# A change to a kernel

A Trainium2 kernel in Tile. Each change is traced through the code before it is run; then its result is given, and at the end why.

## The inputs

From the reference program:

~~~python
D_MODEL = 1024
BATCH = 1
SEQ = 128
DEPTH = 2
DEC_BATCH = 1
DEC_SEQ = 512
PAST_LEN = 256
GRID_W = 64
D_FF = 2816
N_MOD = 9
NORM_EPS = 1e-6
CHUNK = 128
D_SSM = 256
SSM_HEADS = 4
SSM_HEAD_DIM = 64
SSM_STATE = 128
SSM_GROUPS = 2
SSM_CONV = 3
SSM_CONV_CH = D_SSM + 2 * SSM_GROUPS * SSM_STATE
SSM_IN = D_SSM + SSM_CONV_CH + 2 * SSM_HEADS
D_HY = 256
HY_ORDER = 2
HY_CONV = 3
HY_BANDS = 16
HY_EMB = 1 + 2 * HY_BANDS
HY_HIDDEN = 64
HY_FAST_DECAY = 0.3
HY_SLOW_DECAY = 1.5
HY_TARGET = 1e-2
HY_IN = (HY_ORDER + 1) * D_HY
HY_FILT = 2 * HY_ORDER * D_HY
D_RET = 256
RET_HEADS = 4
RET_HEAD_DIM = 64
RET_IN = 4 * D_RET
ATT_HEADS = 4
ATT_KV_HEADS = 2
HEAD_DIM = 64
D_ATT = ATT_HEADS * HEAD_DIM
ATT_IN = D_ATT + 2 * ATT_KV_HEADS * HEAD_DIM
WINDOW = 128
ATT_BLOCK = 128
ROPE_BASE = 10000.0
D_MIX = D_SSM + D_HY + D_RET + D_ATT
D_IN = SSM_IN + HY_IN + RET_IN + ATT_IN
kernel_name = 'hybrid_ssd_hyena_retention_swa_prefix_trunk'
~~~

The reference program's inputs, by name, type and shape:

~~~text
x_prompt: float32 [1, 128, 1024]
x_sample: float32 [1, 512, 1024]
cache_k: float32 [1, 2, 256, 2, 64]
cache_v: float32 [1, 2, 256, 2, 64]
state_ssd: float32 [1, 2, 2, 4, 128, 64]
state_ret: float32 [1, 2, 2, 4, 64, 64]
c: float32 [1, 1024]
c_ctx: float32 [1024]
w_mod: float32 [2, 1024, 9216]
b_mod: float32 [2, 9216]
norm_w: float32 [2, 3, 1024]
ffn_w_in: float32 [2, 2, 1024, 5632]
ffn_w_out: float32 [2, 2, 2816, 1024]
mix_w_in: float32 [2, 1024, 3336]
mix_w_out: float32 [2, 1024, 1024]
ssd_conv_w: float32 [2, 3, 768]
ssd_conv_b: float32 [2, 768]
ssd_dt_bias: float32 [2, 2, 4]
ssd_a_log: float32 [2, 2, 4]
ssd_d: float32 [2, 4]
ssd_norm_w: float32 [2, 256]
hy_conv_w: float32 [2, 3, 768]
hy_conv_b: float32 [2, 768]
hy_w1: float32 [2, 33, 64]
hy_b1: float32 [2, 64]
hy_w2: float32 [2, 64, 64]
hy_b2: float32 [2, 64]
hy_w3: float32 [2, 64, 1024]
hy_freq: float32 [2, 64]
hy_bias: float32 [2, 2, 256]
ret_decay_logit: float32 [2, 2, 4]
ret_gn_w: float32 [2, 256]
attn_q_norm: float32 [2, 64]
attn_k_norm: float32 [2, 64]
attn_sink: float32 [2, 4]
~~~

## The kernel

This version passes the check below. Parts that the changes do not touch are left out, as marked.

~~~python
import math
from contextlib import ExitStack, contextmanager
import numpy as np
import concourse.bass as bass
import concourse.tile as tile
from concourse import mybir
from concourse.masks import make_identity
F32 = mybir.dt.float32
F32R = mybir.dt.float32r
AF = mybir.ActivationFunctionType
ALU = mybir.AluOpType
AX = mybir.AxisListType
PSUM = bass.MemoryType.PSUM
ADD, SUB, MUL, MAX, MIN, POW = ALU.add, ALU.subtract, ALU.mult, ALU.max, ALU.min, ALU.pow
NL = 2
# ... lines 16 to 22 stand in the diff
class PCols:
    def __init__(self):
        self.n = 0
        for name, w in (
            ("norm_w", 24), ("b_mod", 72), ("ssd_cw", 18), ("ssd_cb", 6), ("hy_cw", 18), ("hy_cb", 6),
            ("ssd_nw", 2), ("gn_w", 2), ("dt_bias", 1), ("hy_b1", 1), ("hy_b2", 1), ("hy_fr", 1),
            ("a_log", 8), ("d_skip", 4), ("sink", 4), ("dlog", 8), ("dlog2", 4),
        ):
            setattr(self, name, slice(self.n, self.n + w))
# ... lines 32 to 36 left out
class Trunk:
    def __init__(self, ctx, tc, I, O, tap=None):
        self.ctx, self.tc, self.nc, self.I, self.O = ctx, tc, tc.nc, I, O
        self.tap = tap or (lambda name, ap: None)
    def tt(self, out, a, b, op):
        self.nc.vector.tensor_tensor(out, a, b, op=op)
    def ts(self, out, a, s1, op0, s2=None, op1=None):
        if s2 is None:
            self.nc.vector.tensor_scalar(out, a, s1, None, op0=op0)
        else:
            self.nc.vector.tensor_scalar(out, a, s1, s2, op0=op0, op1=op1)
    def stt(self, out, a, s, b, op0, op1):
        self.nc.vector.scalar_tensor_tensor(out, a, s, b, op0=op0, op1=op1)
    def act(self, out, in_, f, **k):
# ... lines 51 to 71 stand in the diff
        n = int(np.prod(shape))
        t = t[:, :n]
        if len(shape) == 2:
            t = t.rearrange("p (a b) -> p a b", a=shape[0])
        elif len(shape) == 3:
            t = t.rearrange("p (a b c) -> p a b c", a=shape[0], b=shape[1])
        elif len(shape) == 4:
            t = t.rearrange("p (a b c d) -> p a b c d", a=shape[0], b=shape[1], c=shape[2])
        return t
    def small(self, shape, tag, bufs=2, dt=F32):
        return self.sp.tile(shape, dt, tag=tag, name=tag, bufs=bufs)
    def rsqrt(self, out, in_, scale):
        n = in_.shape[0]
        w = int(np.prod(in_.shape[1:]))
        v = self.small([128, 8], "rsq", bufs=4)
        self.ts(v[:n, :w], in_, scale, MUL, EPS, ADD)
        self.nc.gpsimd.tensor_tensor(out, v[:n, :w], self.mhalf[:n, :w], op=POW)
    def setup(self):
        tc, nc, ctx, I = self.tc, self.nc, self.ctx, self.I
        pool = lambda name, bufs=1, **k: ctx.enter_context(tc.tile_pool(name=name, bufs=bufs, **k))
        self.cp = cp = pool("const")
        self.sp = pool("small", 2)
# ... lines 94 to 100 stand in the diff
        self.ones = cp.tile([128, 128], F32, name="ones")
        nc.gpsimd.memset(self.ones, 1.0)
        self.mhalf = cp.tile([128, 8], F32, name="mhalf")
        nc.gpsimd.memset(self.mhalf, -0.5)
        self.sel = cp.tile([128, 2], F32, name="sel")
        self.dma(self.sel, I["sel"])
        cond = cp.tile([128, 8, 2], F32, name="cond")
        self.dma(cond, I["cond"])
        self.cs = cp.tile([128, 8, 32], F32, name="cs")
        nc.gpsimd.memset(self.cs, 0.0)
        self.act(self.cs[:, :, 0:2], cond, AF.Silu)
        self.par = []
        for li in range(NL):
            t = cp.tile([128, PC.n], F32, name=f"par{li}")
# ... lines 115 to 122 stand in the diff
    def ring(self, name, n=640, dt=F32):
        return self.ringp.tile([128, n], dt, tag="ring", name=name)
    def xnew(self):
        t = [self.ring(f"x{m}") for m in range(8)]
        self.x = [[t[m][:, 320 * g : 320 * g + 320] for g in range(2)] for m in range(8)]
    def xload(self, src, behind=False):
        for g in range(2):
            for m in range(8):
                i = self.nc.sync.dma_start(out=self.x[m][g], in_=src[m, :, g * 320 : (g + 1) * 320])
                if behind:
                    self.tc.keep_in_program_order(i)
    def xspill(self, li, g):
        if g == 0:
# ... lines 136 to 143 stand in the diff
        self.dma(self.amask, I["amask"])
        self.rope = cp.tile([128, 2, 4, 64], F32, name="rope")
        self.dma(self.rope, I["rope"])
        self.lag = cp.tile([128, 2, 128], F32, name="lag")
        self.dma(self.lag, I["lag"])
        self.ramp = cp.tile([128, 4], F32, name="ramp")
        self.dma(self.ramp, I["ramp"])
    @contextmanager
    def tmp(self):
        with self.tc.tile_pool(name="tmp", bufs=2, side="right", reuse_waits="tile") as self.tp:
            yield
    def modulation_start(self, li, idx, pool, blocks=range(4)):
        pm = self.par[li]
        for cb in blocks:
            cb += 4 * idx
            ps = self.mx(256)
            for kh in range(2):
                raw = pool.tile([128, 1024], F32, tag="wms", name="wms", bufs=WMS)
                self.dma(raw, self.I["wmod"][cb, kh])
                for kt in range(4):
                    self.mm(ps[32 * kt : 32 * kt + 32, :], self.cs[:, kh * 4 + kt, :],
                            raw[:, kt * 256 : (kt + 1) * 256], start=kh == 0, stop=kh == 1)
            row = pool.tile([128, 256], F32, tag="modrow", name="modrow", bufs=2)
            self.acopy(row, ps)
            p2 = self.mx(2, 2)
            for i in range(2):
                self.mm(p2[:, i, :], row[:, i * 128 : (i + 1) * 128], self.sel)
            b = pm[:, PC.b_mod][:, 2 * cb : 2 * cb + 2]
            self.tt(self.mod[li][:, 2 * cb : 2 * cb + 2, :], p2, b.unsqueeze(2).to_broadcast([128, 2, 2]), ADD)
            self.mod_finish(li, idx, 2 * cb - 8 * idx, 2)
    def mod_finish(self, li, idx, first, count):
        pm = self.par[li]
        m = self.mod[li][:, 8 * idx + first : 8 * idx + first + count, :]
        n, what = divmod(idx, 3)
        if what == 1:
            nw = pm[:, PC.norm_w][:, 8 * n + first : 8 * n + first + count].unsqueeze(2).to_broadcast([128, count, 2])
            self.stt(self.sc[li][:, n, first : first + count], m, 1.0, nw, ADD, MUL)
        elif what == 2:
            self.ts(self.gate[li][:, n, first : first + count], m, 1.0 if n == 1 else 0.5, MUL)
    def condb_start(self, pool):
        cb = pool.tile([128, 2, 1024], F32, name="condb", bufs=1)
        for j in range(4):
            row = self.ring("condrow")[:1, :512]
            self.dma(row, self.I["condr"][j : j + 1])
            ps = self.mx(512)
            self.mm(ps, self.ones[0:1, :], row)
            self.act(cb[:, j // 2, 512 * (j % 2) : 512 * (j % 2) + 512], ps, AF.Silu)
        return cb
    def modulation(self, todo, pool, tiles=range(8), bufs=2, pin=False, cb=None):
        nc = self.nc
        if cb is None:
            cb = pool.tile([128, 2, 1024], F32, name="condb", bufs=1)
            self.dma(cb, self.I["condb"])
            self.act(cb, cb, AF.Silu)
        for li, idx in todo:
            for mt in tiles:
                mt += 8 * idx
                raw = pool.tile([128, 1024], F32, tag="wm", name="wm", bufs=bufs)
                self.dma(raw, self.I["wmodT"][li, mt])
                for st in range(2):
                    junk = pool.tile([128, 1024], mybir.dt.bfloat16, tag="wmj", name="wmj", bufs=1)
                    i = self.modpiece(junk, raw, cb[:, st], self.mod[li][:, mt, st : st + 1])
                    if pin:
                        self.tc.keep_in_program_order(i)
                        if st == 0:
                            yield
                self.tt(self.mod[li][:, mt], self.mod[li][:, mt],
# ... lines 211 to 215 left out
                yield
    def modpiece(self, junk, raw, cb, out):
        return self.nc.vector.tensor_tensor_reduce(junk, raw, cb, 1.0, 0.0, op0=MUL, op1=ADD, accum_out=out)
    def norm_stats(self, g, adder, pin):
        s = self.tp.tile([128, 320], F32, tag="nsum", name="nsum", bufs=2)
        for m in range(8):
            if m == 0:
                self.act(s, self.x[m][g], AF.Square)
            else:
                sq = self.tp.tile([128, 320], F32, tag="nt", name="nsq", bufs=2)
                self.act(sq, self.x[m][g], AF.Square)
                adder.tensor_tensor(s, s, sq, op=ADD)
        ps = self.mx(8)
        for j in range(5):
            i = self.mm(ps[:64, j : j + 1], s[:, 64 * j : 64 * j + 64], self.ones[:, 0:1])
            if pin:
# ... lines 232 to 266 stand in the diff
            self.mm(ps, wh, h, start=k == 0, stop=False)
# ... lines 268 to 351 stand in the diff
        self.ts(a, ps, b, ADD, fr, MUL)
        magic = 12582912.0
        self.ts(k, a, 1.0 / (2.0 * math.pi), MUL, magic, ADD)
        self.ts(k, k, magic, SUB)
        for c in TWO_PI:
            self.stt(a, k, -c, a, MUL, ADD)
        self.ts(a, a, 3.1415925, MIN, -3.1415925, MAX)
        self.act(a, a, AF.Sin)
    def load_tables(self, pool, names=("fe", "fo", "ie")):
        I = self.I
# ... lines 362 to 369 left out
    def filters(self, layers):
        nc, I = self.nc, self.I
        out = {}
        with self.tc.tile_pool(name="filt", bufs=1, reuse_waits="tile") as p:
# ... lines 374 to 384 left out
            for li in layers:
# ... lines 386 to 390 left out
                for L, f0 in ((512, 128), (128, 0)):
                    ps = self.mx(L)
                    self.mm(ps[:64], W1[li], feats[:, f0 : f0 + L])
# ... lines 394 to 396 left out
                    self.mm(ps[:64], W2[li], h1[:64])
# ... lines 398 to 401 left out
                    nt = L // 128
                    for o in range(2):
                        w3 = p.tile([65, 512], F32, tag="w3", name="w3", bufs=1)
                        self.dma(w3, I["hy_w3"][li, o])
                        S = [p.tile([128, 4, 256], F32, tag=f"pm{j}", name=f"pm{j}")[:, :nt] for j in range(2)]
                        for t in range(nt):
                            if L == 512:
                                e, i = divmod(t, 2)
# ... lines 410 to 413 left out
                            self.mm(ps.rearrange("p a b -> p (a b)"), tok, w3)
                            hw = p.tile([128, 2, 256], F32, tag="hw", name="hw", bufs=1)
                            wt = win[:, t if L == 512 else 4]
                            self.tt(hw, ps, wt.unsqueeze(1).to_broadcast([128, 2, 256]), MUL)
                            if t == 0:
                                nc.vector.memset(hw[0:1, 1], 0.0)
                            self.tt(S[0][:, t], hw[:, 0], hw[:, 1], ADD)
                            self.tt(S[1][:, t], hw[:, 0], hw[:, 1], SUB)
                        if L == 512:
                            for c in range(2):
                                for kt in range(2):
                                    kout = p.tile([128, 2, 256], F32, tag="kout", name="kout")
                                    ps = self.mx(2, 256)
                                    for eo, tb in ((0, tab["fe"]), (1, tab["fo"])):
                                        for i in range(2):
                                            self.mm(ps[:, eo], tb[:, c, i, kt * 128 : (kt + 1) * 128], S[c][:, eo * 2 + i],
                                                    start=i == 0, stop=i == 1)
                                    ev = p.tile([128, 256], F32, tag="kev", name="kev", bufs=1)
                                    self.act(ev, ps[:, 0], AF.Copy, scale=1.0 / 512)
                                    self.stt(kout[:, 0], ps[:, 1], 1.0 / 512, ev, MUL, ADD)
                                    if c == 0:
                                        self.stt(kout[:, 1], ps[:, 1], -1.0 / 512, ev, MUL, ADD)
                                    else:
                                        self.stt(kout[:, 1], ps[:, 1], 1.0 / 512, ev, MUL, SUB)
                                    for hc in range(2):
                                        self.dma(ks[o, hc, :, c, :, kt], kout[:, :, hc * 128 : hc * 128 + 128])
                        else:
                            ps = self.mx(2, 256)
                            for c in range(2):
                                self.mm(ps[:, c], tab["c"][:, c], S[c][:, 0])
                            kco = p.tile([128, 2, 256], F32, tag="kout", name="kco")
# ... lines 445 to 461 stand in the diff
        w = self.wload(self.I["mixin"][li, i], 1024)
# ... lines 463 to 471 stand in the diff
        if ncw < CACT[silu]:
            self.act(o, pad[:, 1:642], AF.Identity, scale=W(1), bias=pm[:, cb][:, ncw : ncw + 1])
        else:
            self.ts(o, pad[:, 1:642], W(1), MUL, pm[:, cb][:, ncw : ncw + 1], ADD)
        self.stt(o, pad[:, 0:641], W(0), o, MUL, ADD)
        self.stt(o, pad[:, 2:643], W(2), o, MUL, ADD)
        if silu:
            self.act(o, o, AF.Silu)
        return u
    def hyena(self, li, U, ks, kc):
        nc = self.nc
        Y = U[2]
        with self.tc.tile_pool(name="hy", bufs=1, side=SIDES["hy"], reuse_waits="tile") as p:
            tab = self.load_tables(p)
            for o in range(2):
# ... lines 487 to 490 left out
                self.acopy(vt, pt.rearrange("p a b -> p (a b)"))
# ... lines 492 to 494 left out
                for c in range(2):
                    self.mm(pf[:, c], tab["c"][:, c], vt)
                y = p.tile([128, 2, 256], F32, tag="A", name="cy")
                t = p.tile([128, 2, 256], F32, tag="B", name="ct")
                self.tt(t, pf, kk, MUL)
                self.tt(y[:, 0], t[:, 0], t[:, 1], SUB)
# ... lines 501 to 504 left out
                for h in range(2):
                    for c in range(2):
                        self.mm(pi[:, h], y[:, c, h * 128 : h * 128 + 128], tab["c"][:, 2 + c], start=c == 0, stop=c == 1)
# ... lines 508 to 510 left out
            for o in range(2):
                for h in range(2):
                    src = U[o][h][:, 129:641].rearrange("p (s two) -> p two s", two=2)
                    pt = self.mx(4, 128)
                    for e in range(2):
                        for i in range(2):
                            self.tr(pt[:, 2 * e + i], src[:, e, 128 * i : 128 * i + 128])
                    vt = p.tile([128, 4, 128], F32, tag="vt", name="vt", bufs=2)
                    self.acopy(vt, pt)
# ... lines 520 to 522 left out
                    for c in range(2):
                        pf = self.mx(2, 2, 128)
                        for eo, tb in ((0, tab["fe"]), (1, tab["fo"])):
                            for kt in range(2):
                                for i in range(2):
                                    self.mm(pf[:, eo, kt], tb[:, c, i, kt * 128 : (kt + 1) * 128], vt[:, 2 * eo + i],
# ... lines 529 to 538 left out
                    a = p.tile([128, 2, 2, 128], F32, tag="A", name="A", bufs=1)
                    b = p.tile([128, 2, 2, 128], F32, tag="B", name="B", bufs=1)
# ... lines 541 to 573 left out
    def ssd(self, li, UZ, UX, UB, UC, dtw):
        nc, I, O, pm = self.nc, self.I, self.O, self.par[li]
        Y = UZ
        with self.tc.tile_pool(name="ssd", bufs=1, side=SIDES["ssd"], reuse_waits="tile") as p:
# ... lines 578 to 584 left out
            raw = sm([128, 40], "raw")
# ... lines 586 to 653 left out
            def out1(c):
# ... lines 655 to 658 left out
                EE = []
# ... lines 660 to 672 left out
                M = EE[0]
# ... lines 674 to 715 left out
            st = {}
# ... lines 717 to 722 left out
    def retention(self, li, UQ, UK, UV, UG):
        nc, I, O, pm = self.nc, self.I, self.O, self.par[li]
        Y = UG
        with self.tc.tile_pool(name="ret", bufs=1, side=SIDES["ret"], reuse_waits="tile") as p:
# ... lines 727 to 779 left out
            def out1(c):
                o = 128 * c
                M = sm([128, 2, 2, 128], "M", 2)
# ... lines 783 to 828 left out
            st = {}
# ... lines 830 to 835 left out
    def attention(self, li, UQ, UK, UV):
        nc, I, O, pm = self.nc, self.I, self.O, self.par[li]
        Y = UQ
        with self.tc.tile_pool(name="att", bufs=1, side=SIDES["att"], reuse_waits="tile") as p:
# ... lines 840 to 888 left out
            def scores(c):
# ... lines 890 to 894 left out
                lo, hi = 128 * blocks[0][0], 128 * blocks[-1][0] + 128
                h1 = min(hi, 512)
                mx = self.small([128, 4], "amx")
                sums = self.small([128, 4], "asum", 3)
                mx2 = self.small([128, 4], "amx2")
                sc = [sm([128, 640], "sc", SCB) for h in range(4)]
                for h in range(4):
# ... lines 902 to 915 left out
                    if hi > 512:
                        right = self.mx(128)
# ... lines 918 to 920 left out
                if hi > 512:
                    self.tt(mx, mx, mx2, MAX)
                self.tt(mx, mx, pm[:, PC.sink], MAX)
                neg = self.small([128, 4], "aneg")
                self.ts(neg, mx, -1.0, MUL)
                es = self.small([128, 4], "aes")
                self.tt(es, pm[:, PC.sink], neg, ADD)
                for h in range(4):
                    self.act(sc[h][:, lo:hi], sc[h][:, lo:hi], AF.Exp, bias=neg[:, h : h + 1], accum_out=sums[:, h : h + 1])
                self.act(es, es, AF.Exp)
                self.tt(sums, sums, es, ADD)
                nc.vector.reciprocal(sums, sums)
                return sc, sums, blocks
            def values(c, sc, sums, blocks):
# ... lines 935 to 938 left out
                for h in range(4):
                    kv = h // 2
                    pT = sm([128, 5, 128], "pT", 2)
                    p1 = self.mx(n1, 128)
                    for i in range(n1):
                        b = blocks[i][0]
                        self.tr(p1[:, i], sc[h][:, 128 * b : 128 * b + 128])
                    if h % 2:
                        self.acopy(pT[:, 0:n1], p1)
                    else:
                        nc.vector.tensor_copy(pT[:, 0:n1], p1)
                    if nb > 4:
                        p2 = self.mx(128)
                        b = blocks[4][0]
                        self.tr(p2, sc[h][:, 128 * b : 128 * b + 128])
                        self.acopy(pT[:, 4], p2)
                    for i, (_, src) in enumerate(blocks):
                        v = UV[:, 128 * src : 128 * src + 128] if src >= 0 else cv[:, -1 - src]
                        self.mm(po[:, h], pT[:, i], v[:, 64 * kv : 64 * kv + 64], start=i == 0, stop=i == nb - 1)
                ov = sm([128, 4, 64], "o", 2)
                self.tt(ov, po, sums.unsqueeze(2).to_broadcast([128, 4, 64]), MUL)
# ... lines 960 to 963 left out
                for h in range(2):
                    self.acopy(Y[h][:, o : o + 128], pt[:, h])
# ... lines 966 to 970 left out
            prev = None
            for c in range(5):
                st = scores(c)
                if prev is not None:
                    values(c - 1, *prev)
                prev = st
# ... lines 977 to 982 stand in the diff
        hy = [[self.conv_unit(li, 2 * j + h, PC.hy_cw, PC.hy_cb, 2 * j + h, False) for h in range(2)] for j in range(3)]
        if FPOS[li] == 3:
            kern.update(self.filters([li]))
        YH = self.hyena(li, hy, *kern[li])
        Y = list(YH)
        for name in ORDER:
            if name == "ssd":
                UZ = [self.mix_unit(li, 6 + h, AF.Silu) for h in range(2)]
# ... lines 991 to 1000 stand in the diff
                ur = [self.mix_unit(li, 14 + j, AF.Silu if j >= 6 else AF.Identity) for j in range(8)]
                y = self.retention(li, ur[0:2], ur[2:4], ur[4:6], ur[6:8])
            else:
                ua = [self.mix_unit(li, 22 + j) for j in range(4)]
                y = self.attention(li, ua[0:2], ua[2], ua[3])
# ... lines 1006 to 1011 stand in the diff
                for a, b, st in GCOLS[g]:
                    o = 320 * g + a + (off if st else 0)
                    src = Y[k][:, o : o + b - a]
                    self.acopy(self.hh[k][g][:, a:b], src)
                    self.tt(self.hl[k][g][:, a:b], src, self.hh[k][g][:, a:b].bitcast(F32), SUB)
        self.xnew()
        self.xload(self.xd, XB)
        for part, ks in enumerate(MPARTS[:-1]):
            for k in ks:
                split(k)
            nk = len(ks)
            per = max(1, 8 // nk)
            for b in range(8 // per):
                hi, lo = self.wload(I[f"mixout{part}"][li, b], per * nk * 128)
                for m in range(per):
                    for g in range(2):
                        ps = self.mmp.tile([128, 512], F32, tag="mm", name="mm")[:, :320]
                        self.mm3(ps, [(hi[:, j * 128 : (j + 1) * 128], lo[:, j * 128 : (j + 1) * 128],
                                       self.hh[k][g], self.hl[k][g]) for j, k in enumerate(ks, m * nk)])
                        self.accumulate(li, 1, per * b + m, g, ps)
        for k in MPARTS[-1]:
            split(k)
        with self.tmp():
            ws = [self.wload(I[f"mixout{len(MPARTS) - 1}"][li, b], 1024) for b in range(2)]
            for g in range(2):
                for m in range(8):
                    if g and m == NPOS:
                        next(done, None)
                    ps = self.mmp.tile([128, 512], F32, tag="mm", name="mm")[:, :320]
                    parts = []
                    for k in range(2):
                        b, j = divmod(m * 2 + k, 8)
                        parts.append((ws[b][0][:, j * 128 : (j + 1) * 128], ws[b][1][:, j * 128 : (j + 1) * 128],
                                      self.hh[6 + k][g], self.hl[6 + k][g]))
                    self.mm3(ps, parts)
                    self.accumulate(li, 1, m, g, ps)
                if g:
                    next(done, None)
                done = after_group(g)
                next(done, None)
            next(done, None)
# ... lines 1053 to 1055 left out
    def run(self):
        self.setup()
        with self.tc.tile_pool(name="start", bufs=2, side="right", reuse_waits="tile") as p, self.tmp():
# ... lines 1059 to 1061 left out
            norms = [self.norm(0, 0, g, nc.vector, True) for g in range(2)]
            scale = self.modulation([(0, 1)], p, tiles=range(4, 8), bufs=SMB, cb=cb)
            shift = self.modulation([(0, 0)], p, tiles=range(2 * SPE, 8), bufs=SMB, cb=cb)
            for j in range(2 + SPE):
                self.modulation_start(0, 1 if j < 2 else 0, p, range(j % 2, j % 2 + 1) if j < 4 else range(j - 2, j - 1))
                for gen in (scale, scale) if j < 2 else (shift,):
                    next(gen, None)
                for g in range(2):
                    if j == SORD[g] or j == SORD[2 + g]:
# ... lines 1071 to 1103 stand in the diff
            self.mix(li, kern, n2)
            for m in range(8):
                for g in range(2):
                    self.tap(f"x2_{li}_{m}_{g}", self.x[m][g])
            if li + 1 < NL:
# ... lines 1109 to 1114 stand in the diff
MPARTS = (0, 1, 2, 3, 4, 5), (6, 7)
FPOS = (0, 0)
# ... lines 1117 to 1124 stand in the diff
RATES = 1.5, 1.0, 1.0, 1.0
# ... lines 1126 to 1139 stand in the diff
    c = np.ascontiguousarray
    r = {}
    x = np.concatenate([a["x_prompt"][0], a["x_sample"][0]], axis=0)
    r["xT"] = c(x.T.reshape(8, 128, 640))
    cond = np.stack([a["c_ctx"], a["c"][0]], axis=0)
# ... lines 1145 to 1151 left out
    r["ffnin"] = c(w.transpose(0, 1, 5, 4, 3, 2, 6).reshape(NL, 2, 44, 128, 1024))
    w = a["ffn_w_out"].reshape(NL, 2, 22, 128, 8, 128).transpose(0, 1, 4, 3, 2, 5)
    r["ffnoutA"] = c(w[:, :, :, :, :KMAIN].reshape(NL, 2, 8, 128, KMAIN * 128))
    w = w[:, :, :, :, KMAIN:].transpose(0, 1, 2, 4, 3, 5).reshape(NL, 2, 3, 8, 128, 128)
    r["ffnoutB"] = c(w.transpose(0, 1, 2, 4, 3, 5).reshape(NL, 2, 3, 128, 1024))
# ... lines 1157 to 1164 left out
    first = {"ssd": 0, "ret": 512, "att": 768}
    rows = np.concatenate([np.arange(256, 512)] + [np.arange(first[n], first[n] + 256) for n in ORDER])
    w = a["mix_w_out"][:, rows, :].reshape(NL, 8, 128, 8, 128)
    for part, ks in enumerate(MPARTS):
# ... lines 1169 to 1213 left out
    up = (i[:, None] <= i[None, :]).astype(f)
    r["tri"] = c(np.stack([up, up.T], axis=1))
    left = np.where(i[None, :] >= i[:, None], 0, NEG).astype(f)
    right = np.where(i[None, :] <= i[:, None], 0, NEG).astype(f)
# ... lines 1218 to 1252 left out
    ws = wins[1].reshape(256, 2, 256).transpose(1, 0, 2).reshape(4, 128, 256)
# ... lines 1254 to 1259 left out
def build(tc, I, O, tap=None):
    with ExitStack() as ctx:
        Trunk(ctx, tc, I, O, tap).run()
def kernel(**inputs):
# ... lines 1264 to 1267 left out
    I = {k: nc.dram_tensor(f"in_{k}", v.shape, mybir.dt.from_np(v.dtype), kind="ExternalInput").ap()
# ... lines 1269 to 1278 left out
~~~

## The check

Each version is built for the chip and then run in the instruction-level simulator with its race detector on. The run must end, and the outputs must be finite and agree with the reference within bounds. A version can fail by a data race, a semaphore race, a deadlock, NaN or inf, wrong values, a read of memory that it has not written, or a refusal by the build. The simulator fills memory that was never written with NaN and refuses most reads of bytes that still belong to an earlier tile. Tile gives a tile its slot at its first write; tiles of one tag take their slots in the order in which the code first writes them, while other ready work may be reordered; a deadlock over slots is found when the kernel is built. The race detector takes semaphore waits and drains, with what follows from them, as order. Queue order serves between TensorE's matmuls and transposes, except in the row-tile case below; on another engine it does not order a compute instruction's write after an earlier compute instruction's read, whatever the distance. It also counts as data races, when nothing orders them, two engines on one PSUM bank and 32-partition quadrant, reads included; two matmuls from different row tiles of one tiling mode into one bank and quadrant; and two Pool instructions in which different Q7 cores both read or both write the same 16 partitions, the cores being counted from each operand's start partition. A wait on an engine's compute instruction covers its earlier compute instructions. Most reads of SBUF or PSUM bytes last written under another tensor's name are refused, padding included.

## Change 1, to the kernel above

~~~diff
--- before.py
+++ after.py
@@ -16,7 +16,7 @@
 EPS = 1e-6
 NEG = -1.0e30
 GCOLS = ((0, 128, 0), (128, 320, 1)), ((0, 320, 1),)
-FFN_CHUNKS = (6, 5, 4, 4, 3)
+FFN_CHUNKS = (4, 4, 4, 4, 3, 3)
 KMAIN = 19
 def coff(c):
     return 0 if c == 0 else 129 + 128 * (c - 1)
@@ -51,21 +51,20 @@
         self.nc.scalar.activation(out, in_, f, **k)
     def acopy(self, out, in_):
         self.nc.scalar.copy(out, in_)
-    def ccopy(self, out, in_):
-        if CGACT:
-            self.acopy(out, in_)
-        else:
-            self.nc.vector.tensor_copy(out, in_)
     def dma(self, out, in_):
         self.nc.sync.dma_start(out=out, in_=in_)
-    def mm(self, out, lhsT, rhs, start=True, stop=True):
-        return self.nc.tensor.matmul(out, lhsT=lhsT, rhs=rhs, start=start, stop=stop)
+    def mm(self, out, lhsT, rhs, start=True, stop=True, **k):
+        return self.nc.tensor.matmul(out, lhsT=lhsT, rhs=rhs, start=start, stop=stop, **k)
     def tr(self, out, in_):
         n = in_.shape[0]
         b = in_.base_partition()
         self.nc.tensor.transpose(out, in_, self.ident[b : b + n, b : b + n])
     def mx(self, *shape):
-        t = self.mxp.tile([128, 512], F32, tag="mx", name="mx")
+        self.turn = (self.turn + 1) % 5
+        if self.wide and self.turn >= 3:
+            t = self.xtp.tile([128, 512], F32, tag="xt", name="mx")
+        else:
+            t = self.mxp.tile([128, 512], F32, tag="mx", name="mx")
         return self.shaped(t, shape)
     @staticmethod
     def shaped(t, shape):
@@ -94,7 +93,9 @@
         self.wp = pool("w", 3)
         self.ringp = pool("ring", NB)
         self.mmp = pool("mmp", 3, space=PSUM)
-        self.mxp = pool("mxp", 5, space=PSUM)
+        self.xtp = pool("xtp", 2, space=PSUM)
+        self.mxp = pool("mxp", 3, space=PSUM)
+        self.turn, self.wide = 0, False
         self.drp = pool("dr", 1, space=bass.MemoryType.DRAM)
         self.ident = cp.tile([128, 128], F32, name="ident")
         make_identity(nc, self.ident)
@@ -115,8 +116,11 @@
             self.dma(t, I["par"][li])
             self.par.append(t)
         self.xnew()
-        self.hw = [[cp.tile([128, 8, 322 if g == 0 else 320], F32R, name=f"h{p}{g}") for g in range(2)] for p in "hl"]
-        self.hh, self.hl = ([[self.hw[p][g][:, m, 0:320] for g in range(2)] for m in range(8)] for p in range(2))
+        self.H0 = [cp.tile([128, 4, 2, 320], F32R, name=f"h0{p}") for p in "hl"]
+        self.HX = [cp.tile([128, 4, 320], F32R, name=f"hx{p}") for p in "hl"]
+        self.H3 = [cp.tile([128, 4, 320], F32R, name=f"h3{p}") for p in "hl"]
+        self.hh, self.hl = ([[self.H0[p][:, m % 4, m // 4], (self.HX, self.H3)[m // 4][p][:, m % 4]] for m in range(8)]
+                            for p in range(2))
         self.mod = [cp.tile([128, 72, 2], F32, name=f"mod{li}") for li in range(NL)]
         self.sc = [cp.tile([128, 3, 8, 2], F32, name=f"sc{li}") for li in range(NL)]
         self.gate = [cp.tile([128, 3, 8, 2], F32, name=f"gate{li}") for li in range(NL)]
@@ -136,8 +140,8 @@
             self.xd = self.drp.tile([8, 128, 640], F32, name=f"xd{li}")
         for m in range(8):
             self.dma(self.xd[m, :, g * 320 : (g + 1) * 320], self.x[m][g])
-    def setup_mix(self):
-        cp, nc, I = self.cp, self.nc, self.I
+    def setup_mix(self, cp):
+        I = self.I
         self.tri = cp.tile([128, 2, 128], F32, name="tri")
         self.dma(self.tri, I["tri"])
         self.amask = cp.tile([128, 640], F32, name="amask")
@@ -232,35 +236,68 @@
                 self.tc.keep_in_program_order(i)
         rs = self.small([64, 5], "nrs")
         self.rsqrt(rs, ps[:64, 0:5], 1.0 / 1024)
-        dg = self.tp.tile([64, 5, 64], F32, tag="ndg", name="ndg", bufs=1)
+        dg = self.tp.tile([128, 320], F32, tag="nt", name="ndg", bufs=2)[:64].rearrange("p (a b) -> p a b", a=5)
         self.tt(dg, self.ident[:64, :64].unsqueeze(1).to_broadcast([64, 5, 64]),
                 rs.unsqueeze(2).to_broadcast([64, 5, 64]), MUL)
         pb = self.mx(320)
         self.mm(pb, self.ones[:64, :], dg.rearrange("p a b -> p (a b)"))
         return pb
-    def shifts(self, li, n):
-        sh = self.mod[li][:, 24 * n : 24 * n + 8, :]
-        self.acopy(self.hw[0][0][:, :, 320:322], sh)
-        self.tt(self.hw[1][0][:, :, 320:322], sh, self.hw[0][0][:, :, 320:322].bitcast(F32), SUB)
+    def normed(self, li, n, g, j, pb):
+        t = self.ring("hb").rearrange("p (a b) -> p a b", a=2)
+        for i in range(2):
+            m = j + 4 * i
+            self.tt(t[:, i], self.x[m][g], pb, MUL)
+            for a, b, st in GCOLS[g]:
+                self.act(t[:, i, a:b], t[:, i, a:b], AF.Identity, scale=self.sc[li][:, n, m, st : st + 1],
+                         bias=self.mod[li][:, 24 * n + m, st : st + 1])
+        return t
+    def split(self, hi, lo, t):
+        self.acopy(hi, t)
+        self.tt(lo, t, hi.bitcast(F32), SUB)
     def norm(self, li, n, g, adder=None, pin=False):
         pb = self.norm_stats(g, adder or self.nc.gpsimd, pin)
         yield
-        for m in range(0, 8, 2):
-            t = self.tp.tile([128, 2, 320], F32, tag="nx", name="nx", bufs=NXB)
-            for i in range(2):
-                for a, b, st in GCOLS[g]:
-                    self.stt(t[:, i, a:b], self.x[m + i][g][:, a:b], self.sc[li][:, n, m + i, st : st + 1], pb[:, a:b], MUL, MUL)
-            hi = self.hw[0][g][:, m : m + 2, 0:320]
-            self.acopy(hi, t)
-            self.tt(self.hw[1][g][:, m : m + 2, 0:320], t, hi.bitcast(F32), SUB)
-    def wload(self, src, n):
+        kept = []
+        for j in range(4):
+            t = self.normed(li, n, g, j, pb)
+            if g == 0:
+                self.split(self.H0[0][:, j], self.H0[1][:, j], t)
+            else:
+                if n == 1:
+                    self.split(self.HX[0][:, j], self.HX[1][:, j], t[:, 0])
+                self.split(self.H3[0][:, j], self.H3[1][:, j], t[:, 1])
+                if n != 1:
+                    kept.append(t)
+                    if not pin:
+                        self.sums(j, t)
+        if pin and g:
+            yield
+            for j in range(4):
+                self.sums(j, kept[j])
+    def sums(self, j, t):
+        b = lambda p, i: self.H0[p][:, j, i].bitcast(F32)
+        q = self.ring("hq").rearrange("p (a b) -> p a b", a=2)
+        r = self.ring("hr").rearrange("p (a b) -> p a b", a=2)
+        self.tt(r[:, 0], t[:, 0], b(0, 0), SUB)
+        self.tt(r[:, 0], r[:, 0], b(1, 0), SUB)
+        self.tt(q[:, 0], t[:, 0], t[:, 1], SUB)
+        self.split(self.HX[0][:, j], self.HX[1][:, j], r[:, 0])
+        self.tt(q[:, 1], t[:, 1], r[:, 0], SUB)
+        self.split(self.T[0][:, j, 0:2], self.T[1][:, j, 0:2], q)
+        self.tt(r[:, 1], b(0, 1), q[:, 1], SUB)
+        self.tt(r[:, 1], r[:, 1], b(1, 1), ADD)
+        self.split(self.T[0][:, j, 2], self.T[1][:, j, 2], r[:, 1])
+    @contextmanager
+    def factors(self):
+        with self.tc.tile_pool(name="fac", bufs=1, side="left", reuse_waits="tile") as p:
+            self.T = [p.tile([128, 4, 3, 320], F32R, name=f"t{q}") for q in "hl"]
+            yield
+    def rawload(self, src, n):
         raw = self.wp.tile([128, 1024], F32, tag="raw", name="raw", bufs=RB)[:, :n]
         self.dma(raw, src)
-        hi = self.wp.tile([128, 1024], F32R, tag="hi", name="hi", bufs=WB)[:, :n]
-        lo = self.wp.tile([128, 1024], F32R, tag="lo", name="lo", bufs=WB)[:, :n]
-        self.acopy(hi, raw)
-        self.tt(lo, raw, hi.bitcast(F32), SUB)
-        return hi, lo
+        return raw
+    def wload(self, src, n):
+        return self.wsplit(self.rawload(src, n))
     def mm3(self, ps, parts):
         last = len(parts) - 1
         for k, (wh, wl, h, l) in enumerate(parts):
@@ -268,84 +305,146 @@
             self.mm(ps, wh, l, start=False, stop=False)
             self.mm(ps, wl, h, start=False, stop=k == last)
     def unit(self, w, g, M=128):
-        n = 322 if g == 0 else 320
-        ps = self.mmp.tile([128, 512], F32, tag="mm", name="mm")[:M, :n]
+        ps = self.mmp.tile([128, 512], F32, tag="mm", name="mm")[:M, :320]
         hi, lo = w
         self.mm3(ps, [(hi[:, k * M : (k + 1) * M], lo[:, k * M : (k + 1) * M],
-                       self.hw[0][g][:, k, :n], self.hw[1][g][:, k, :n]) for k in range(8)])
+                       self.hh[k][g], self.hl[k][g]) for k in range(8)])
         return ps
+    def wsplit(self, t):
+        n = int(np.prod(t.shape[1:]))
+        hi = self.wp.tile([128, 1024], F32R, tag="hi", name="hi", bufs=WB)[:, :n]
+        lo = self.wp.tile([128, 1024], F32R, tag="lo", name="lo", bufs=WB)[:, :n]
+        self.acopy(hi, t)
+        self.tt(lo, t, hi.bitcast(F32), SUB)
+        return hi, lo
+    def factor(self, which):
+        if which in ("B11", "B21"):
+            return [[self.H0[p][:, j, which == "B21"] for p in range(2)] for j in range(4)]
+        if which in ("B22", "T1"):
+            return [[(self.H3 if which == "B22" else self.HX)[p][:, j] for p in range(2)] for j in range(4)]
+        return [[self.T[p][:, j, ("T3", "T2", "T4").index(which)] for p in range(2)] for j in range(4)]
+    def product(self, ps, w, half, which, first, last):
+        for j, (h, l) in enumerate(self.factor(which)):
+            c = slice(512 * half + 128 * j, 512 * half + 128 * j + 128)
+            k = {} if first else {"skip_group_check": True}
+            self.mm(ps, w[0][:, c], h, start=first and j == 0, stop=False, **k)
+            self.mm(ps, w[0][:, c], l, start=False, stop=False, **k)
+            self.mm(ps, w[1][:, c], h, start=False, stop=j == 3, **k)
     def accumulate(self, li, n, m, g, ps):
         for a, b, st in GCOLS[g]:
             xs = self.x[m][g][:, a:b]
             self.stt(xs, ps[:, a:b], self.gate[li][:, n, m, st : st + 1], xs, MUL, ADD)
+    def quad(self, li, w, f, sp, mp, halves, ahead=None):
+        nc = self.nc
+        gate, up = ahead or (self.rawload(self.I["ffnin"][li, w, 2 * f + i], 1024) for i in range(2))
+        a11, a12, a21, a22 = gate[:, :512], gate[:, 512:], up[:, :512], up[:, 512:]
+        sa = sp.tile([128, 2, 512], F32, tag="sa", name="sa", bufs=1)
+        sb = sp.tile([128, 2, 512], F32, tag="sb", name="sb", bufs=SB)
+        add = lambda o, a, b, op: nc.gpsimd.tensor_tensor(o, a, b, op=op)
+        ab = self.wsplit(gate)
+        add(sa[:, 0], a21, a11, SUB)
+        add(sb[:, 0], a21, a22, ADD)
+        add(sa[:, 1], sb[:, 0], a11, SUB)
+        add(sb[:, 1], a12, sa[:, 1], SUB)
+        new = lambda pool, tag, name: pool.tile([128, 512], F32, tag=tag, name=name)[:, :320]
+        A, B, C = new(self.mmp, "mm", "mm"), new(self.xtp, "xt", "mb"), new(self.xtp, "xt", "mc")
+        sg = mp.tile([128, 640], F32, tag="sg", name="sg", bufs=2)
+        gu = mp.tile([128, 640], F32, tag="gu", name="gu", bufs=2)
+        def copied(ps, name):
+            t = mp.tile([128, 320], F32, tag="cp", name=name, bufs=3)
+            self.acopy(t, ps)
+            return t
+        self.product(B, ab, 1, "B21", True, True)
+        self.product(A, ab, 0, "B11", True, False)
+        p1 = copied(A, "p1")
+        self.tt(sg[:, :320], B, p1, ADD)
+        self.act(sg[:, :320], sg[:, :320], AF.Silu)
+        wa = self.wsplit(sa.rearrange("p a b -> p (a b)"))
+        self.product(C, wa, 0, "T3", True, False)
+        p7 = copied(C, "p7")
+        yield
+        w4 = self.wsplit(a22)
+        self.product(A, wa, 1, "T2", False, False)
+        q = copied(A, "q")
+        self.product(C, w4, 0, "T4", False, True)
+        self.tt(gu[:, :320], C, q, ADD)
+        self.tt(gu[:, :320], gu[:, :320], sg[:, :320], MUL)
+        gh = self.ring("gh", 640, F32R)
+        gl = self.ring("gl", 640, F32R)
+        if halves:
+            self.split(gh[:, :320], gl[:, :320], gu[:, :320])
+        yield
+        wb = self.wsplit(sb.rearrange("p a b -> p (a b)"))
+        self.product(A, wb, 0, "T1", False, False)
+        self.tt(gu[:, 320:], A, p7, ADD)
+        yield
+        self.product(A, wb, 1, "B22", False, True)
+        self.act(sg[:, 320:], A, AF.Silu)
+        self.tt(gu[:, 320:], gu[:, 320:], sg[:, 320:], MUL)
+        o = 320 if halves else 0
+        self.split(gh[:, o:], gl[:, o:], gu[:, o:])
+        self.G.append([(gh[:, 320 * g : 320 * g + 320], gl[:, 320 * g : 320 * g + 320]) for g in range(2)])
     def ffn(self, li, w, todo, rate, after_group, ahead=()):
         I, n = self.I, 2 * w
-        ff = 0
-        with self.tc.tile_pool(name="ffn", bufs=2, side="right", reuse_waits="tile") as mp, self.tmp(), \
-                self.tc.tile_pool(name="mods", bufs=1, side="right", reuse_waits="tile") as modp:
+        pool = lambda name: self.tc.tile_pool(name=name, bufs=2, side="right", reuse_waits="tile")
+        with pool("ws") as sp, pool("ffn") as mp, pool("mods") as modp, self.tmp():
             mods = self.modulation(todo, modp, bufs=MBUF, pin=PIN) if todo else iter(())
             credit = 0.0
-            for ci, nk in enumerate(FFN_CHUNKS):
-                G = []
-                for f in range(ff, ff + nk):
-                    wg, wu = (ahead[i] if 2 * f + i < len(ahead) else self.wload(I["ffnin"][li, w, 2 * f + i], 1024)
-                              for i in range(2))
-                    gh = self.ring("gh", 640, F32R)
-                    gl = self.ring("gl", 640, F32R)
+            self.G = []
+            def finish(q):
+                for _ in q:
+                    pass
+            def down(ff, nk):
+                G, self.G = self.G[:nk], self.G[nk:]
+                for m in range(8):
+                    hi, lo = self.wload(I["ffnoutA"][li, w, m, :, ff * 128 : (ff + nk) * 128], nk * 128)
                     for g in range(2):
-                        c = slice(320 * g, 320 * g + 320)
-                        pg = self.unit(wg, g)
-                        if g == 0:
-                            cg = mp.tile([128, 2, 2], F32, tag="cg", name="cg", bufs=3)
-                            self.ccopy(cg[:, 0], pg[:, 320:322])
-                        t = mp.tile([128, 320], F32, tag="sg", name="sg", bufs=3)
-                        for a, b, st in GCOLS[g]:
-                            self.act(t[:, a:b], pg[:, a:b], AF.Silu, bias=cg[:, 0, st : st + 1])
-                        pu = self.unit(wu, g)
-                        if g == 0:
-                            self.ccopy(cg[:, 1], pu[:, 320:322])
-                        p = mp.tile([128, 320], F32, tag="gu", name="gu")
-                        for a, b, st in GCOLS[g]:
-                            self.stt(p[:, a:b], pu[:, a:b], cg[:, 1, st : st + 1], t[:, a:b], ADD, MUL)
-                        self.acopy(gh[:, c], p)
-                        self.tt(gl[:, c], p, gh[:, c].bitcast(F32), SUB)
-                        credit += 2.0 if ci == 0 else rate
-                        while credit >= 1.0:
-                            next(mods, None)
-                            credit -= 1.0
-                    G.append([(gh[:, 320 * g : 320 * g + 320], gl[:, 320 * g : 320 * g + 320]) for g in range(2)])
-                if ci == len(FFN_CHUNKS) - 1:
-                    for _ in mods:
-                        pass
-                if ci < len(FFN_CHUNKS) - 1:
-                    for m in range(8):
-                        hi, lo = self.wload(I["ffnoutA"][li, w, m, :, ff * 128 : (ff + nk) * 128], nk * 128)
-                        for g in range(2):
-                            ps = self.mmp.tile([128, 512], F32, tag="mm", name="mm")[:, :320]
-                            self.mm3(ps, [(hi[:, k * 128 : (k + 1) * 128], lo[:, k * 128 : (k + 1) * 128]) + G[k][g]
-                                          for k in range(nk)])
-                            self.accumulate(li, n, m, g, ps)
-                        next(mods, None)
-                else:
-                    ws = [self.wload(I["ffnoutB"][li, w, b], 1024) for b in range(3)]
-                    for g in range(2):
-                        for m in range(8):
-                            if g and m == NPOS:
-                                next(done, None)
-                            ps = self.mmp.tile([128, 512], F32, tag="mm", name="mm")[:, :320]
-                            parts = []
-                            for k in range(nk):
-                                b, j = divmod(m * nk + k, 8)
-                                parts.append((ws[b][0][:, j * 128 : (j + 1) * 128],
-                                              ws[b][1][:, j * 128 : (j + 1) * 128]) + G[k][g])
-                            self.mm3(ps, parts)
-                            self.accumulate(li, n, m, g, ps)
-                        if g:
-                            next(done, None)
-                        done = after_group(g)
+                        ps = self.mmp.tile([128, 512], F32, tag="mm", name="mm")[:, :320]
+                        self.mm3(ps, [(hi[:, k * 128 : (k + 1) * 128], lo[:, k * 128 : (k + 1) * 128]) + G[k][g]
+                                      for k in range(nk)])
+                        self.accumulate(li, n, m, g, ps)
+                    next(mods, None)
+            ends = [sum(FFN_CHUNKS[: i + 1]) for i in range(len(FFN_CHUNKS))]
+            prev = None
+            for f in range(22):
+                q = self.quad(li, w, f, sp, mp, f == 21, ahead if f == 0 else None)
+                next(q)
+                if prev is not None:
+                    next(prev)
+                next(q)
+                if prev is not None:
+                    finish(prev)
+                    if f in ends:
+                        ci = ends.index(f)
+                        down(f - FFN_CHUNKS[ci], FFN_CHUNKS[ci])
+                prev = q
+                credit += 4.0 if f < FFN_CHUNKS[0] else 2.0 * rate
+                while credit >= 1.0:
+                    next(mods, None)
+                    credit -= 1.0
+            finish(prev)
+            for _ in mods:
+                pass
+            nk = FFN_CHUNKS[-1]
+            ws = [self.wload(I["ffnoutB"][li, w, b], 1024) for b in range(3)]
+            G = self.G
+            for g in range(2):
+                for m in range(8):
+                    if g and m == NPOS:
                         next(done, None)
+                    ps = self.mmp.tile([128, 512], F32, tag="mm", name="mm")[:, :320]
+                    parts = []
+                    for k in range(nk):
+                        b, j = divmod(m * nk + k, 8)
+                        parts.append((ws[b][0][:, j * 128 : (j + 1) * 128],
+                                      ws[b][1][:, j * 128 : (j + 1) * 128]) + G[k][g])
+                    self.mm3(ps, parts)
+                    self.accumulate(li, n, m, g, ps)
+                if g:
                     next(done, None)
-                ff += nk
+                done = after_group(g)
+                next(done, None)
+            next(done, None)
     def sin(self, pool, a, ps, b, fr):
         n, L = a.shape
         k = pool.tile([64, 512], F32, tag="sk", name="sk")[:, :L]
@@ -445,17 +544,14 @@
                             self.act(kco, ps, AF.Copy, scale=1.0 / 128)
                             self.dma(kc[o], kco)
         return out
-    def evacuate(self, ps, g, out, cg, func=AF.Identity):
-        if g == 0:
-            self.ccopy(cg, ps[:, 320:322])
-        for a, b, st in GCOLS[g]:
-            self.act(out(320 * g + a, 320 * g + b), ps[:, a:b], func, bias=cg[:, st : st + 1])
+    def evacuate(self, ps, g, out, func=AF.Identity, apart=False):
+        for a, b in ((0, 128), (128, 320)) if apart and g == 0 else ((0, 320),):
+            self.act(out(320 * g + a, 320 * g + b), ps[:, a:b], func)
     def mix_unit(self, li, i, func=AF.Identity):
         w = self.wload(self.I["mixin"][li, i], 1024)
         u = self.ring(f"u{i}", 644)
-        cg = self.small([128, 2], "ucg", 4)
         for g in range(2):
-            self.evacuate(self.unit(w, g), g, lambda a, b: u[:, a:b], cg, func)
+            self.evacuate(self.unit(w, g), g, lambda a, b: u[:, a:b], func)
         return u
     def conv_unit(self, li, i, cw, cb, ncw, silu):
         pm = self.par[li]
@@ -463,9 +559,8 @@
         pad = self.ring("pad", 644)
         for z in (0, 129, 642):
             self.nc.gpsimd.memset(pad[:, z : z + 1], 0.0)
-        cg = self.small([128, 2], "ucg", 4)
         for g in range(2):
-            self.evacuate(self.unit(w, g), g, lambda a, b: pad[:, a + 1 + (a >= 128) : b + 1 + (a >= 128)], cg)
+            self.evacuate(self.unit(w, g), g, lambda a, b: pad[:, a + 1 + (a >= 128) : b + 1 + (a >= 128)], apart=True)
         W = lambda k: pm[:, cw][:, 3 * ncw + k : 3 * ncw + k + 1]
         u = self.ring(f"u{i}", 644)
         o = u[:, 0:641]
@@ -977,6 +1072,17 @@
             values(4, *prev)
         return Y
     def mix(self, li, kern, after_group):
+        with self.tc.tile_pool(name="mixc", bufs=1, side="left", reuse_waits="tile") as p:
+            self.setup_mix(p)
+            self.wide = True
+            Y = self.mixers(li, kern)
+            self.wide = False
+        with ExitStack() as ctx:
+            self.fac = ctx
+            ctx.enter_context(self.factors())
+            self.mix_out(li, Y, after_group)
+            self.fac = ctx.pop_all()
+    def mixers(self, li, kern):
         I = self.I
         if FPOS[li] == 2:
             kern.update(self.filters([li]))
@@ -991,10 +1097,9 @@
                 sc = [self.conv_unit(li, 8 + j, PC.ssd_cw, PC.ssd_cb, j, True) for j in range(6)]
                 w = self.wload(I["mixdt"][li], 64)
                 dtw = []
-                cg = self.small([128, 2], "ucg", 4)[:8]
                 for g in range(2):
                     d = self.ring("dtw")[:8]
-                    self.evacuate(self.unit(w, g, M=8), g, lambda a, b: d[:, a - 320 * g : b - 320 * g], cg)
+                    self.evacuate(self.unit(w, g, M=8), g, lambda a, b: d[:, a - 320 * g : b - 320 * g])
                     dtw.append(d[:, :320])
                 y = self.ssd(li, UZ, sc[0:2], sc[2:4], sc[4:6], dtw)
             elif name == "ret":
@@ -1006,6 +1111,9 @@
             for h in range(2):
                 self.tap(f"y{name}_{li}_{h}", y[h][:, 0:640])
             Y += y
+        return Y
+    def mix_out(self, li, Y, after_group):
+        I = self.I
         def split(k):
             off = 1 if k < 2 else 0
             for g in range(2):
@@ -1071,33 +1179,29 @@
                         next(norms[g], None)
             for _ in shift:
                 pass
-            self.shifts(0, 0)
-            ahead = [self.wload(self.I["ffnin"][0, 0, i], 1024) for i in range(2)]
+            ahead = [self.rawload(self.I["ffnin"][0, 0, i], 1024) for i in range(2)]
             for n in norms:
                 next(n, None)
+        self.fac = ExitStack()
+        self.fac.enter_context(self.factors())
+        next(norms[1], None)
         kern = self.filters([0]) if FPOS[0] == 0 else {}
-        self.setup_mix()
         todo = [[(0, i) for i in range(2, TSPLIT[0])], [(0, i) for i in range(TSPLIT[0], 9)] + [(1, i) for i in range(TSPLIT[1])],
                 [(1, i) for i in range(TSPLIT[1], TSPLIT[2])], [(1, i) for i in range(TSPLIT[2], 9)]]
         for li in range(NL):
             def n1(g):
-                if g == 0:
-                    self.shifts(li, 1)
                 yield from self.norm(li, 1, g)
                 self.xspill(li, g)
             def n2(g):
-                if g == 0:
-                    self.shifts(li, 2)
                 yield from self.norm(li, 2, g)
             def n3(g):
                 if li + 1 < NL:
-                    if g == 0:
-                        self.shifts(li + 1, 0)
                     yield from self.norm(li + 1, 0, g)
                 else:
                     self.store(g)
                     yield
             self.ffn(li, 0, todo[2 * li], RATES[2 * li], n1, () if li else ahead)
+            self.fac.close()
             for m in range(8):
                 for g in range(2):
                     self.tap(f"x1_{li}_{m}_{g}", self.x[m][g])
@@ -1109,6 +1213,7 @@
                 if FPOS[1] == 0:
                     kern.update(self.filters([li + 1]))
             self.ffn(li, 1, todo[2 * li + 1], RATES[2 * li + 1], n3)
+        self.fac.close()
 ORDER = ("ssd", "att", "ret")
 SIDES = {"hy": "left", "ssd": "right", "ret": "left", "att": "right"}
 XB = False
@@ -1117,8 +1222,6 @@
 ALAG = 2
 RLAG = 1
 SLAG = 1
-NXB = 2
-CGACT = True
 MBUF = 2
 NPOS = 8
 TSPLIT = 8, 3, 8
@@ -1126,14 +1229,15 @@
 PIN = True
 WB = 3
 EACT = 1
-RB = 2
-WMS = 6
-SMB = 4
+RB = 3
+SB = 2
+WMS = 5
+SMB = 3
 SPE = 4
 CACT = 0, 0
-SORD = 0, 0, 2, 9
+SORD = 0, 0, 9, 9
 SCB = 8
-NB = 22
+NB = 18
 def prepare(inp):
     a = {k: np.asarray(v) for k, v in inp.items()}
     f = np.float32
~~~

### Trace

1. Hunks in order.
- `FFN_CHUNKS` becomes (4,4,4,4,3,3).
- `ccopy` goes. `mm` forwards keywords. `mx` picks `xt` or `mx` by `self.turn`.
- PSUM pools become 3+2+3.
- `hw` is replaced by `H0`, `HX`, `H3`; `hh`/`hl` become views of them.
- `setup_mix` takes a pool.
- `ndg` moves to tag `nt`. `shifts` goes; the shift is applied in `normed`. `sums` and `factors` (tiles `T`) are new.
- `wload` is split into `rawload` and `wsplit`. `unit` reads 320 columns.
- `factor`, `product`, `quad` are new and `ffn` is rewritten.
- `evacuate` loses `cg`.
- `mix` is cut in two around `mixc` and `fac`.
- `run` follows. RB=3, SB=2, WMS=5, SMB=3, NB=18, SORD changes.

2. Is the seven-product algebra right? With h halves by k and by token group: B11=`H0[:,j,0]`, B21=`H0[:,j,1]`, B12=`t[:,0]`, B22=`t[:,1]`. `sums` gives `r0`=B12−B11=T1, `q0`=B12−B22=−T3, `q1`=B22−T1=T2, `r1`=B21−T2=−T4. Weights: `sa0`=A21−A11=−S3, `sb0`=S1, `sa1`=S2, `sb1`=A12−S2=S4. Then A=P1, B=P2, so gate g0=P1+P2. C=(−S3)(−T3)=P7, copied to `p7`; adding A22·(−T4) gives P7−P4. `q`=P1+P6, so `C`+`q`=P1+P6+P7−P4, which is up g0. A+P5+`p7` is up g1, and A+P3 is gate g1. All four match Winograd's form.

3. Do the halves address the right columns? `product` reads 512·half+128j. `wsplit(gate)` has A11 then A12; `wa` has −S3, S2; `wb` has S1, S4; `w4` is 512 wide and used with half 0. `("T3", "T2", "T4").index` matches `T[:, j, 0:2]`=q and slot 2=r1. Consistent.

4. Accumulation flags. A starts once (`start=first and j == 0`), and later products use start False. The PSUM page says a matmul without `first_mm` adds where the bit is set, and nothing else starts in A's bank, since each tile holds its own. Reads between the products are tile dependencies. B and C start alike. `skip_group_check` acceptance by the builder is not shown.

5. Slots of `hi`/`lo` (3). Trip f writes `ab`,`wa` (f), `wb` (f−1), `w4` (f). At `w4` the live ones are `wa`, `wb(f-1)`, `w4`: three, with `ab` dead after the A and B products. PE order is B,A,C(f), T1(f−1), T2 and T4(f), B22(f−1), after which all are free for `down`. `raw` (3): `up(f)` dies at `w4(f)`, before the next trip's `up` is needed. Trip 0 uses `ahead`; middle trips load; trip 21 has no successor and `finish(prev)` ends it. No cycle.

6. `cp` (3): at `p7(f+1)` live are `p7(f)` and `p7(f+1)`: two; `q(f+1)` follows `p7(f)`'s reader in code. `sg`, `gu`, `sb` overlap two trips with two slots. `sa` dies inside its own stage. `xt`: B is gone after `sg`, C after stage 2. `mm`: A(f) and A(f−1), later A(f) plus two for `down`. These hold.

7. Ring at 18. The x tiles take 8. At f=4 `G` holds four pairs, 8 more, and `gh(4)`/`gl(4)` bring 18 exactly; the next pair is needed only after `down` is issued. The trip-21 early write has 8+2+2+2=14. Mixers: ret has Y 6 plus 8 units, 14; `mix_out` has Y 8 plus x 8, 16. Ring uses in omitted mixer lines cannot be counted.

8. Is the gate ready at the first `down`? Trips 0..3 give credit 4 each, 16 steps. With `pin`, each tile yields twice, so 8 tiles need 16. Step 16 runs the last tile to its second yield, past the lines before it. `down` happens at f=4 before more credit. Exactly enough; `todo[1]` and `todo[3]` begin with index 8 likewise, and `todo[2]` needs nothing since (1,2) sits in `todo[1]`.

9. Shifts: `normed` reads `self.mod` at 24n+m. At the start, SORD 9 is never met by j=0..5, so the second norm stage runs after `for _ in shift`; index 0 comes from `modulation_start`. In `ffn`, `for _ in mods` precedes `after_group`; indices 3,4, then 6,7, then (1,0),(1,1) are all drained by then. Closed.

10. PSUM hold at start: both `pb` tiles live from j=0 while `modulation_start` uses `mx`, now 3. One slot remains; `ps` is released by `acopy(row, ps)` before `p2`, and `p2` by its `tt`. Serial, not stuck. In `norm_stats`, g=1: pb0, ps, pb1 are three.

11. `wide` rotation: attention's `po` stays over several `mx` calls; in `xt` it leaves one slot, in `mx` two. A stall needs a class fully held. Printed code holds one long tile; the omitted ssd and retention lines cannot be checked.

12. Lifetimes. `T` is in `fac`, opened before `next(norms[1], None)`, which writes it; `kept` tiles are in the ring, outside the closed `start` pool. `self.fac.close()` comes after ffn 0, `mixc` opens and closes, then `factors` reopens inside `mix_out`, and `pop_all` keeps it through ffn 1 and the next ffn 0. Left side is last-in first-out, with `hy`, `ret`, `filt` nested. `setup_mix(p)` reloads its tables each layer. `HX` holds B12 for n=1 and T1 otherwise, matching its readers.

13. SBUF in the ffn, bytes per partition. Const without h: ident 512, ones 512, mhalf 32, sel 32, cond 64, cs 1024, par 2·736, mod 1152, sc 384, gate 384: 5568. H 40960. wp 9·4096=36864. Ring 18·2592=46656. T 30720. `ws` 12288. `ffn` 14080. `mods` 8192+8192+2048=18432. `tmp` 5120. Sum 210688; visible small tiles add about 544, giving 211232. The SBUF page gives about 208 KiB, so about 1,600 remain for omitted small tags. It fits on what is printed, narrowly. Filters with `fac` open run without 49920 bytes of ffn pools.

14. Evacuation: conv g=0 writes pad 1..129 and 130..322, g=1 322..642, zeros at 0, 129, 642. dt: `d[:, a - 320*g : b - 320*g]` is 0..320. `ndg` writes 64 partitions and the matmul reads 64. Pool's sums run SBUF to SBUF, all 128 partitions, so the GPSIMD page's PSUM ban is not touched. Every new two-input Vector operation has at most one PSUM input (`B`+`p1`, `C`+`q`, `A`+`p7`, `x`·`pb`).

15. Weighing: no printed line fails. Remaining risks are a slot deadlock in omitted ssd or retention lines, and the narrow space margin. The riskiest new access is the continued accumulation into A after it has been read, closed by its sole `start=first and j == 0` and the tile dependency. The forecast is that this version passes.

Verdict before the run: it passes the check (chance of passing: 75 in 100).

### Result

The version passed the check. It also gave the right result on a Trainium2 chip.

## Why change 1 passed

A near version read memory that it had not written, or went out of bounds:

~~~text
RuntimeError: Attempt to read data for sbuf tensor mod0_112 (id: 28) accessed memory that's uninitialized
~~~

From that version to this one:

~~~diff
--- before.py
+++ after.py
@@ -1236,5 +1236,5 @@
 SPE = 4
 CACT = 0, 0
-SORD = 0, 0, 2, 9
+SORD = 0, 0, 9, 9
 SCB = 8
 NB = 18
~~~

The weakest place was the first norm, because it now reads the shift. `normed` passes `bias=self.mod[li][:, 24 * n + m, st : st + 1]`. In the kernel before the change `norm` took only `self.sc` from the modulation, and `self.shifts(0, 0)` read the shift after the start loop, so `SORD = 0, 0, 2, 9` was harmless there.

In the start loop, `modulation_start(0, 1 if j < 2 else 0, ...)` writes two shift columns per trip: 0 and 1 at j=2, 2 and 3 at j=3, 4 and 5 at j=4, 6 and 7 at j=5. With `SPE = 4`, `range(2 * SPE, 8)` is empty, so the `shift` generator writes none.

With `SORD[2]` at 2, the second stage of `norms[0]` is traced at j=2. Its first pair has m=0 and m=4, and column 4 is likely the unwritten read that the message reports on `mod0_112`. The rule comes from the message and the check: most reads, this bias among them, must follow a write of those bytes.

With 9, no j from 0 to 5 matches `j == SORD[2 + g]`. The stage therefore runs in `for n in norms:`, after all eight columns are written.

The trace in hindsight. The forecast was right, and step 9 decided it: it named the shift read, SORD 9, and `modulation_start` as the writer.

Step 7 is false twice. "`gh(4)`/`gl(4)` bring 18 exactly": they are first written in `finish(prev)` of trip 5, after `down`, so 8+8=16 are held in code order. "The trip-21 early write has 8+2+2+2=14": pair 20 is written later, so that write makes 12, and 14 comes afterwards.

Step 5 says "Trip 0 uses `ahead`". That holds only for the first of the four `ffn` calls; in the other three `ahead` is empty, so `quad` loads in trip 0 as well.

Step 12 says "reopens inside `mix_out`"; `mix` enters `self.factors()` before calling `mix_out`.

Steps 7 and 11 left ssd and retention lines open, and step 4 left `skip_group_check` open. The result settles the build's acceptance, the slots, and the space margin of step 13.

To carry over. When a change moves a term such as a bias into an earlier stage, recheck every schedule constant that places that stage against the loop trip in which the last column of the term is written.
